# A change to a kernel

A Trainium2 kernel in Tile. Each change is traced through the code before it is run; then its result is given, and at the end why.

## The inputs

From the reference program:

~~~python
D_MODEL = 1024
BATCH = 1
SEQ = 1024
DEPTH = 1
D_INNER = 2 * D_MODEL
D_ATTN = D_INNER // 2
D_SSM = D_INNER - D_ATTN
SB_HEAD_DIM = 64
SB_HEADS = D_ATTN // SB_HEAD_DIM
SSM_HEAD_DIM = 64
SSM_HEADS = D_SSM // SSM_HEAD_DIM
SSM_GROUPS = 2
SSM_STATE = 128
CONV_WIDTH = 4
SSD_CHUNK = 128
Q_BLOCK = 128
NORM_EPS = 1e-6
D_XBC = D_SSM + 2 * SSM_GROUPS * SSM_STATE
D_PROJ = 4 * D_ATTN + D_XBC + SSM_HEADS + D_SSM
DT_MIN = 1e-3
DT_MAX = 1e-1
kernel_name = "hybrid_stickbreak_ssd_layer"
_drawn_inputs = setup_inputs
def setup_inputs(seed: int = 0) -> dict:
    key = jax.random.key(seed)
    ks = jax.random.split(key, 16)
    f = jnp.float32
    nrm = jax.random.normal
    x = nrm(ks[0], (BATCH, SEQ, D_MODEL), f)
    c = nrm(ks[1], (BATCH, D_MODEL), f)
    w_ada = nrm(ks[2], (DEPTH, D_MODEL, 3 * D_MODEL), f) * D_MODEL ** -0.5
    b_ada = 0.02 * nrm(ks[3], (DEPTH, 3 * D_MODEL), f)
    norm_in_gain = 1.0 + 0.1 * nrm(ks[4], (DEPTH, D_MODEL), f)
    w_in = nrm(ks[5], (DEPTH, D_MODEL, D_PROJ), f) * D_MODEL ** -0.5
    conv_w = nrm(ks[6], (DEPTH, CONV_WIDTH, D_XBC), f) * CONV_WIDTH ** -0.5
    conv_b = 0.02 * nrm(ks[7], (DEPTH, D_XBC), f)
    dt0 = jnp.exp(jax.random.uniform(ks[8], (DEPTH, SSM_HEADS), f, math.log(DT_MIN), math.log(DT_MAX)))
    dt_bias = dt0 + jnp.log(-jnp.expm1(-dt0))
    a_log = jnp.log(jax.random.uniform(ks[9], (DEPTH, SSM_HEADS), f, 1.0, 16.0))
    d_skip = 1.0 + 0.1 * nrm(ks[10], (DEPTH, SSM_HEADS), f)
    sb_norm_gain = 1.0 + 0.1 * nrm(ks[11], (DEPTH, D_ATTN), f)
    ssm_norm_gain = 1.0 + 0.1 * nrm(ks[12], (DEPTH, D_SSM), f)
    w_out = nrm(ks[13], (DEPTH, D_INNER, D_MODEL), f) * D_INNER ** -0.5
    norm_f_gain = 1.0 + 0.1 * nrm(ks[14], (D_MODEL,), f)
    return {"x": x, "c": c, "w_ada": w_ada, "b_ada": b_ada, "norm_in_gain": norm_in_gain,
            "w_in": w_in, "conv_w": conv_w, "conv_b": conv_b, "dt_bias": dt_bias,
            "a_log": a_log, "d_skip": d_skip, "sb_norm_gain": sb_norm_gain,
            "ssm_norm_gain": ssm_norm_gain, "w_out": w_out, "norm_f_gain": norm_f_gain}
def setup_inputs(seed=0):
    import zlib
    import numpy as np
    out = dict(_drawn_inputs(seed))
    spreads = {}
    factors = {'conv_b': 7.982, 'd_skip': 4.35}
    for name, (base, spread) in spreads.items():
        noise = np.random.default_rng([zlib.crc32(name.encode()), seed]).standard_normal(out[name].shape)
        drawn = base * np.exp(spread * noise) if base else spread * noise
        out[name] = jnp.asarray(drawn.astype(out[name].dtype))
    for name, factor in factors.items():
        out[name] = (out[name] * factor).astype(out[name].dtype)
    return out
~~~

## The kernel

This version passes the check below. Parts that the changes do not touch are left out, as marked.

~~~python
from contextlib import ExitStack, nullcontext
import concourse.bass as bass
import concourse.tile as tile
from concourse import mybir
from concourse.masks import make_identity
from concourse._compat import with_exitstack
F32 = mybir.dt.float32
F32R = mybir.dt.float32r
AF = mybir.ActivationFunctionType
ALU = mybir.AluOpType
AX = mybir.AxisListType
P = 128
S = 1024
D = 1024
KT = 8
TB = 8
HALF = 512
DP = 6672
EPS = 1e-6
C_Q, C_K, C_V, C_Z, C_XBC, C_DT, C_ZS = 0, 1024, 2048, 3072, 4096, 5632, 5648
@with_exitstack
def hybrid_layer_kernel(
# ... lines 23 to 40 left out
):
    nc = tc.nc
    pinned = [False]
    def K(ins):
        return tc.keep_in_program_order(ins) if pinned[0] else ins
    class Engine:
        def __init__(self, eng):
            self.eng = eng
        def __getattr__(self, name):
            op = getattr(self.eng, name)
            return lambda *args, **kw: K(op(*args, **kw))
    V, A, G, SP = Engine(nc.vector), Engine(nc.scalar), Engine(nc.gpsimd), Engine(nc.sync)
    T = nc.tensor
    cp = ctx.enter_context(tc.tile_pool(name="cp", bufs=1))
    hp = ctx.enter_context(tc.tile_pool(name="hp", bufs=1))
    wp = ctx.enter_context(tc.tile_pool(name="wp", bufs=2))
    sp = ctx.enter_context(tc.tile_pool(name="sp", bufs=2))
    op = ctx.enter_context(tc.tile_pool(name="op", bufs=2))
    dr = ctx.enter_context(tc.tile_pool(name="dr", bufs=1, space=bass.MemoryType.DRAM))
    pj = ctx.enter_context(tc.tile_pool(name="pj", bufs=2, space=bass.MemoryType.PSUM))
    pz = ctx.enter_context(tc.tile_pool(name="pz", bufs=4, space=bass.MemoryType.PSUM))
    pt = ctx.enter_context(tc.tile_pool(name="pt", bufs=1, space=bass.MemoryType.PSUM))
    pv = ctx.enter_context(tc.tile_pool(name="pv", bufs=1, space=bass.MemoryType.PSUM))
    uid = [0]
    def mk(pool, tag, shape, dtype=F32, bufs=None):
        uid[0] += 1
        kw = {} if bufs is None else {"bufs": bufs}
        return pool.tile(shape, dtype, tag=tag, name=f"{tag}_{uid[0]}", **kw)
    def const(name, shape, dtype=F32):
        return cp.tile(shape, dtype, tag=name, name=name)
    def big(dtype=F32):
        return mk(sp, "big", [P, S], dtype, bufs=8)
    def duo(dtype=F32):
        return mk(sp, "be", [P, 2, S], dtype, bufs=4)
    def bank(pool, tag):
        return mk(pool, tag, [P, HALF])
# ... lines 77 to 80 left out
    rows = mk(sp, "cbm", [P, 2, P], bufs=2)[:, 0, :]
    pinned[0] = True
    A.dma_start(rows[0:8, :], c.rearrange("o (k p) -> (o k) p", p=P))
    A.dma_start(rows[8:24, :], b_ada[:, 0:2048].rearrange("o (k p) -> (o k) p", p=P))
# ... lines 85 to 99 left out
    V.tensor_scalar_mul(cact, cact, 0.5)
    G.affine_select(out=tri, in_=ones, compare_op=ALU.is_ge, fill=0.0, base=0,
                    pattern=[[1, P]], channel_multiplier=-1)
    late_at = {}
# ... lines 104 to 116 left out
    def late_consts():
        tmp4, dsk, dtb, alog = (late_at[n] for n in ("tmp4", "dsk", "dtb", "alog"))
        trigt = tmp4[:, 0, :]
        G.affine_select(out=trigt, in_=ones, compare_op=ALU.is_gt, fill=0.0, base=0,
                        pattern=[[-1, P]], channel_multiplier=1)
        dsk_rows = tmp4[0:8, 2, :]
# ... lines 123 to 137 left out
    def run(gen):
        for _ in gen:
            pass
    def chain(*gens):
        for g_ in gens:
            yield from g_
    def weave(*parts, until_first=False):
        live = [[g_, tot, 0.0] for g_, tot in parts]
        head = live[0]
        while live if not until_first else head in live:
            it = min(live, key=lambda z: z[2] / z[1])
            try:
                it[2] += next(it[0])
            except StopIteration:
                live.remove(it)
    left = [0.0]
    h_hi, h_lo = [None] * KT, [None] * KT
    def wraw(tag="raw"):
        return mk(wp, tag, [P, 544], bufs=2)
    n_pair = [0]
    def wpair(n):
        i = n_pair[0] % 4
        n_pair[0] += 1
        hi, lo = (mk(wp, f"{tag}{i}", [P, 544], F32R, bufs=1) for tag in ("whi", "wlo"))
        return hi[:, :n], lo[:, 32:32 + n] if n == HALF else lo[:, :n]
    def split(raw, n, room=None):
        hi, lo = room or wpair(n)
        if pinned[0]:
            V.tensor_copy(hi, raw[:, :n])
        else:
            A.copy(hi, raw[:, :n])
        V.tensor_tensor(lo, raw[:, :n], hi.bitcast(F32), op=ALU.subtract)
        return hi, lo
    def load_f(col, tag="raw"):
        return [load_piece(("f", col, g), tag) for g in range(2)]
    def split_f(halves):
        return [split(raw, HALF) for raw in halves]
    pieces, ready, raws, asked = [], [], [], []
    at = {"split": 0, "wide": 0, "done": 0}
    row, stored = {}, set()
    def load_piece(piece, tag="raw"):
        kind, a, g = piece[0], piece[1], piece[2]
        raw = wraw(tag)
# ... lines 181 to 196 left out
    def load_upto(n):
        while len(raws) < min(len(pieces), n):
            asked.append(clock[0])
            raws.append(load_piece(pieces[len(raws)]))
    def ahead(now=False):
        n = at["split"]
        if n == len(pieces):
            return False
        load_upto(n + 1)
        if clock[0] < asked[n] + 3.5 and not now:
            return False
        kind, a, g = pieces[n][0], pieces[n][1], pieces[n][2]
        raw = raws[n]
        if kind in "gb":
            sl = slice(g * HALF, (g + 1) * HALF)
            if kind == "b":
                gate = row["sum"][0:1, sl]
                V.tensor_tensor(gate, gate, raw[0:1, :], op=ALU.add)
            elif a == 0:
                if g == 0:
                    row["sum"] = mk(sp, "sq", [P, S], bufs=2)
                V.tensor_scalar_mul(row["sum"][:, sl], raw, cact[:, 0:1])
            else:
                V.scalar_tensor_tensor(row["sum"][:, sl], raw, cact[:, a:a + 1], row["sum"][:, sl],
                                       op0=ALU.mult, op1=ALU.add)
        else:
            if at["wide"] - at["done"] == 5:
                return False
            room = [mk(sp, "st", [P, HALF], F32R, bufs=2) for _ in range(2)] if at["wide"] % 5 == 4 else None
            ready.append(split(raw, HALF, room))
            at["wide"] += 1
        at["split"] += 1
        after(2.0, lambda: load_upto(n + 3))
        return True
    def take(n):
        while len(ready) < n:
            assert ahead(True)
        got = ready[:n]
        del ready[:n]
        return got
    def used(n=1):
        at["done"] += n
    def mm_f(ps, wts, k, b):
        ws = slice(k % 4 * P, (k % 4 + 1) * P)
        whi, wlo = wts[k // 4]
        for n, (w, h) in enumerate(((whi, h_hi[k]), (whi, h_lo[k]), (wlo, h_hi[k]))):
            K(T.matmul(ps, w[:, ws], h[:, b * HALF:(b + 1) * HALF],
                       start=(k == 0 and n == 0), stop=(k == KT - 1 and n == 2)))
    def inproj_f(col, evac, between=None):
        wts = take(2) if pinned[0] else split_f(load_f(col))
        for b in range(2):
            ps = bank(pj, "pj")
            for k in range(KT):
                mm_f(ps, wts, k, b)
                if pinned[0]:
                    ahead()
                    if b and k % 4 == 3:
                        used()
                left[0] = 0.7 * (KT - 1 - k)
                yield 0.7
            evac(b, ps)
            if between:
                yield between(b)
    def inproj_v(vc, with_dt, v_tiles, dt_raw, extra=None):
        n = 272 if with_dt else 256
        wts = {}
        if not with_dt:
            for q, (whi, wlo) in enumerate(take(4)):
                for k in range(2):
                    wts[2 * q + k] = (whi, wlo, slice(k * n, (k + 1) * n))
        else:
            for k0 in range(0, KT, 2):
                raw = wraw()
                rv = raw[:, :2 * n].rearrange("p (k f) -> p k f", f=n)
# ... lines 271 to 278 left out
        for i in range(TB):
            ps = bank(pj, "pj")
            ts_ = slice(i * P, (i + 1) * P)
            for k in range(KT):
                whi, wlo, ws = wts[k]
                K(T.matmul(ps[:, :n], h_hi[k][:, ts_], whi[:, ws], start=(k == 0), stop=False))
                K(T.matmul(ps[:, :n], h_hi[k][:, ts_], wlo[:, ws], start=False, stop=False))
                if i == 0 and extra:
                    extra(ps[:, n:n + TB], k)
                K(T.matmul(ps[:, :n], h_lo[k][:, ts_], whi[:, ws], start=False, stop=(k == KT - 1)))
                if not with_dt:
                    ahead()
                    if i == TB - 1 and k % 2:
                        used()
                if k == 3:
                    left[0] = 1.4
                    yield 1.4
            if i == 0 and extra:
                extra(ps[:, n:n + TB], KT)
            for j in range(2):
                A.copy(v_tiles[j][:, i * P:(i + 1) * P], ps[:, j * P:(j + 1) * P])
            if with_dt:
                A.copy(dt_raw[:, i, :], ps[:, 256:272])
            left[0] = 0.0
            yield 1.4
    def v_alloc():
        return [mk(sp, "v", [P, S], bufs=3) for _ in range(2)]
    xt = [None] * TB
    ssq = const("ssq", [P, TB])
    cact32 = mk(sp, "st", [P, 8, 32], bufs=2)
    V.memset(cact32, 0.0)
    V.tensor_copy(cact32[:, :, 0:1], cact.unsqueeze(2))
    def load_x(i):
        xt[i] = big()
        SP.dma_start(xt[i], x[0, i * P:(i + 1) * P, :])
    HOMES = (("hl", range(0, 4)), ("hl", range(4, 8)), ("bc", None), ("be", None))
    aws = {}
    def load_ada(c_):
        tag, at_ = HOMES[c_]
        tiles_ = []
        for n in range(4):
            if tag == "hl":
                t_ = hp.tile([P, S], F32, tag=f"hl{at_[n]}", name=f"aw{c_}_{n}")
# ... lines 322 to 333 left out
        aws[c_] = tiles_
    w_raw, w_hi, w_lo = [None] * KT, [None] * KT, [None] * KT
    spare = []
    def load_w4(k):
        if k >= 6:
            w_raw[k] = wraw()[:, :HALF]
        else:
            if k % 2 == 0:
                spare.append(mk(sp, "v", [P, 2, HALF], bufs=3))
            w_raw[k] = spare[-1][:, k % 2]
        SP.dma_start(w_raw[k], w_in[0][k * P:(k + 1) * P, C_XBC:C_XBC + HALF])
    w_far = {}
    def split_w4(k, eng=None):
        if k < 4:
            w_hi[k], w_lo[k] = wpair(HALF)
# ... lines 349 to 359 left out
    def split_lo(k):
        V.tensor_tensor(w_lo[k], w_raw[k], w_hi[k].bitcast(F32), op=ALU.subtract)
# ... lines 362 to 378 left out
    def norm_sq(i):
        junk = mk(op, "om", [P, 1028], bufs=2)
        A.activation(junk[:, :S], xt[i], AF.Square, accum_out=ssq[:, i:i + 1])
    def norm_rt(i):
        A.activation(rstd[:, i:i + 1], ssq[:, i:i + 1], AF.Sqrt, scale=1.0 / D, bias=eps_t[:, 0:1])
        V.reciprocal(rstd[:, i:i + 1], rstd[:, i:i + 1])
    def norm_by(i, c0=0, c1=S):
        V.tensor_scalar_mul(xt[i][:, c0:c1], xt[i][:, c0:c1], rstd[:, i:i + 1])
    def norm_x(i):
        norm_sq(i), norm_rt(i), norm_by(i)
    sums = mk(sp, "th", [P, 2, HALF], bufs=1)
    pas = {}
    def ada_mm(c_, n=0, last=True):
        if n == 0:
            pas[c_] = bank(pj, "pj")
        for q in range(4):
            K(T.matmul(pas[c_][32 * q:32 * q + 32, :], cact32[:, 4 * n + q, :],
                       aws[c_][2 * n + q // 2][:, q % 2].rearrange("p s f -> p (s f)"),
                       start=(n == 0), stop=last))
    def ada_sum(c_, kks=range(4, 8), join=True):
        acc_ = sums[:, c_ % 2]
        for kk in kks:
            aw_ = aws[c_][kk // 2][:, kk % 2].rearrange("p s f -> p (s f)")
            if kk == 4:
                V.tensor_scalar_mul(acc_, aw_, cact[:, kk:kk + 1])
            else:
                V.scalar_tensor_tensor(acc_, aw_, cact[:, kk:kk + 1], acc_, op0=ALU.mult, op1=ALU.add)
        if join:
            V.tensor_tensor(acc_, acc_, pas[c_], op=ALU.add)
    def ada_turn(c_):
        pa = bank(pj, "pj")
        for n in range(4):
            K(T.matmul(pa[:, n:n + 1], sums[:, c_ % 2, n * P:(n + 1) * P], ones[:, 0:1], start=True, stop=True))
        return pa
    def ada_add(c_, pa):
        k2 = slice(2 * c_, 2 * c_ + 2)
        V.tensor_tensor(shc[:, k2], pa[:, 0:2], cols[:, 8 + 2 * c_:10 + 2 * c_], op=ALU.add)
        V.tensor_tensor(gsc[:, k2], pa[:, 2:4], cols[:, 16 + 2 * c_:18 + 2 * c_], op=ALU.add)
        V.scalar_tensor_tensor(gsc[:, k2], gsc[:, k2], 1.0, cols[:, 24 + 2 * c_:26 + 2 * c_],
                               op0=ALU.add, op1=ALU.mult)
    hfs = duo()
    n_mod = [0]
    def turn_x(k, hb, ptt=None, qs=range(4)):
        if ptt is None:
            ptt = bank(pt, "pt") if n_mod[0] % 2 else bank(pv, "pv")
            n_mod[0] += 1
        for q in qs:
            K(T.transpose(ptt[:, q * P:(q + 1) * P], xt[hb * 4 + q][:, k * P:(k + 1) * P], ident))
        return ptt
    def h_full(k, hb, ptt, c0=0, c1=HALF, full_v=False):
        if hb == 0 and c0 == 0:
            h_hi[k] = hp.tile([P, S], F32R, tag=f"hh{k}", name=f"hh{k}")
            h_lo[k] = hp.tile([P, S], F32R, tag=f"hl{k}", name=f"hl{k}")
        sl = slice(hb * HALF + c0, hb * HALF + c1)
# ... lines 433 to 439 left out
        hf_at[k, hb, c0] = hf
    def h_low(k, hb, ptt=None, c0=0, c1=HALF):
        sl = slice(hb * HALF + c0, hb * HALF + c1)
        V.tensor_tensor(h_lo[k][:, sl], hf_at.pop((k, hb, c0)), h_hi[k][:, sl].bitcast(F32), op=ALU.subtract)
    def modulate(k, hb, ptt=None, c0=0, c1=HALF, full_v=False):
        ptt = turn_x(k, hb) if ptt is None else ptt
        h_full(k, hb, ptt, c0, c1, full_v)
        h_low(k, hb, ptt, c0, c1)
    hf_at = {}
    us = []
    def mm_h(k, hb, fs_=range(4), c0=0, c1=HALF):
        sl = slice(hb * HALF + c0, hb * HALF + c1)
# ... lines 452 to 455 left out
        for f, n in todo:
            if k == 0 and n == 0 and c0 == 0:
                acc[f] = bank(pz, "pz")
            w, h = terms[n]
            K(T.matmul(acc[f][:, c0:c1], w[:, f * P:(f + 1) * P], h[:, sl],
                       start=(k == 0 and n == 0 and c0 == 0), stop=(k == KT - 1 and n == 2)))
            if k == KT - 1 and n == 2:
                if hb == 0:
                    us.append(conv_buf(f >= 2))
                conv_in(us[f], hb, acc[f])
    def conv_in(u, b, ps):
        A.copy(u[:, 3 + b * HALF:3 + (b + 1) * HALF], ps)
    def conv_buf(wide=False):
        u = duo().rearrange("p u s -> p (u s)") if wide else mk(op, "om", [P, 1028], bufs=2)
        G.memset(u[:, 0:3], 0.0)
        return u
    acc = {}
    def fillers(n):
        pf = bank(pz, "pz")
        for _ in range(n):
            K(T.matmul(pf[:, :P], ident, ident, start=True, stop=True))
    fillers(6)
    norm_x(0)
    ada_mm(0, 0, False)
    pts = [bank(pv, "pv"), bank(pt, "pt")]
    def turn_pair(i):
        for k in range(2):
            turn_x(k, 0, pts[k], (i,))
# ... lines 484 to 515 left out
    modulate(0, 0, pts[0], *half[1])
    ada_sum(1, (5,), False)
    modulate(1, 0, pts[1], *half[1])
    ada_sum(1, (6, 7))
    mm_h(0, 0, range(4), *half[1])
    for c_ in range(1, 4):
# ... lines 522 to 534 left out
        if c_ < 3:
            ada_mm(c_ + 1)
            mid = (0, 0, 1, 3)[c_ + 1]
            ada_sum(c_ + 1, range(4, 4 + mid - 1), False)
            if c_ == 1:
                split_lo(k + 3)
            modulate(k + 2, 0, pts[0])
            ada_sum(c_ + 1, (3 + mid,), False)
            modulate(k + 3, 0, pts[1])
            ada_sum(c_ + 1, range(4 + mid, 8))
# ... lines 545 to 553 left out
    mm_h(7, 0, (0, 1))
    modulate(0, 1, full_v=True)
    norm_by(6, 256), norm_by(7, 256)
    mm_h(7, 0, (2, 3))
    modulate(1, 1, full_v=True)
    mm_h(0, 1, (0, 1))
    modulate(2, 1)
# ... lines 561 to 565 left out
    trigt, acT, dtb, dcol, cw, aneg = late_consts()
    pinned[0] = False
    def conv_post(j, u, dst):
        A.activation(dst, u[:, 3:3 + S], AF.Identity, scale=cw[:, 36 + j:37 + j], bias=cw[:, 48 + j:49 + j])
        for tap in range(2, -1, -1):
            V.scalar_tensor_tensor(dst, u[:, tap:tap + S], cw[:, 12 * tap + j:12 * tap + j + 1],
                                   dst, op0=ALU.mult, op1=ALU.add)
        th = mk(sp, "th", [P, S], bufs=1)
        A.activation(th, dst, AF.Tanh)
        V.scalar_tensor_tensor(dst, th, 1.0, dst, op0=ALU.add, op1=ALU.mult)
    def conv_tile(j, dst):
        box = []
        def evac(b, ps):
            if b == 0:
                box.append(conv_buf())
            conv_in(box[0], b, ps)
        yield from inproj_f(C_XBC + j * P, evac)
        conv_post(j, box[0], dst)
    u_d = dr.tile([KT, P, S], F32, tag="u_d", name="u_d")
    y_d = dr.tile([KT, P, S], F32, tag="y_d", name="y_d")
    sq_s = mk(sp, "sq", [P, S], bufs=2)
    xs = [None] * 8
    Cg, Bg = [None, None], [None, None]
    for j in range(4):
        xs[j] = big()
# ... lines 591 to 593 left out
    dt_raw = tmp3[:, 3, :].rearrange("p (i h) -> p i h", h=16)
    run(inproj_v(0, True, v_cur, dt_raw))
    def xs_tiles(js):
        for j in js:
            xs[j] = big()
            yield from conv_tile(j, xs[j])
    def bc_tiles(g):
        Cg[g] = mk(sp, "bc", [P, S], bufs=4)
        yield from conv_tile(10 + g, Cg[g])
        Bg[g] = mk(sp, "bc", [P, S], bufs=4)
        yield from conv_tile(8 + g, Bg[g])
    dt_f = dt_raw.rearrange("p i h -> p (i h)")
    V.tensor_tensor(dt_raw, dt_raw, dtb.unsqueeze(1).broadcast_to([P, TB, 16]), op=ALU.add)
# ... lines 607 to 612 left out
    V.tensor_tensor(ex, ex, den, op=ALU.mult)
    usq = den
    V.tensor_tensor(usq, ex, ex, op=ALU.mult)
    ser = tmp3[:, 2, :]
    NT = 10
    V.tensor_scalar(ser, usq, 1.0 / (2 * NT + 1), 1.0 / (2 * NT - 1), op0=ALU.mult, op1=ALU.add)
    for n in range(NT - 2, -1, -1):
        V.tensor_tensor(ser, ser, usq, op=ALU.mult)
        V.tensor_scalar_add(ser, ser, 1.0 / (2 * n + 1))
    V.tensor_tensor(ser, ser, ex, op=ALU.mult)
    dt_t = const("dt_t", [P, TB, 16])
    dt_tf = dt_t.rearrange("p i h -> p (i h)")
    V.tensor_scalar(dt_tf, dt_f, 0.0, None, op0=ALU.max)
    V.scalar_tensor_tensor(dt_tf, ser, 2.0, dt_tf, op0=ALU.mult, op1=ALU.add)
    ld = tmp3[:, 1, :].rearrange("p (i h) -> p i h", h=16)
    ldf = ld.rearrange("p i h -> p (i h)")
    V.tensor_tensor(ld, dt_t, aneg.unsqueeze(1).broadcast_to([P, TB, 16]), op=ALU.mult)
    pr = bank(pt, "pt")
    K(T.matmul(pr[:, 0:P], tri, ldf, start=True, stop=True))
    K(T.matmul(pr[:, P:2 * P], trigt, ldf, start=True, stop=True))
    K(T.matmul(pr[:, 2 * P:3 * P], ldf, tri, start=True, stop=True))
    acum = const("acum", [P, TB, 16])
    V.tensor_copy(acum.rearrange("p i h -> p (i h)"), pr[:, 0:P])
# ... lines 636 to 638 left out
    acT_d = dr.tile([P, P], F32, tag="acT_d", name="acT_d")
    A.dma_start(acT_d, acT)
    run(bc_tiles(0))
    def ssd_group(g):
        Ct, Bt = Cg[g], Bg[g]
        st = None
        hs = slice(8 * g, 8 * g + 8)
        def load_abc(ch):
            am = duo().rearrange("p u (h t) -> p u h t", t=P)
            r0 = ch * 16 + 8 * g
            A.dma_start(am[:, 0], acT_d[r0:r0 + 8, :].unsqueeze(0).broadcast_to([P, 8, P]))
            return am
        ams = [load_abc(0), load_abc(1)]
        decay = None
        for ch in range(TB):
            ts_ = slice(ch * P, (ch + 1) * P)
# ... lines 655 to 665 left out
            pc = bank(pt, "pt")
            K(T.matmul(pc[:, 0:P], Bt[:, ts_], Ct[:, ts_], start=True, stop=True))
            K(T.transpose(pc[:, P:2 * P], Bt[:, ts_], ident))
            cbm = mk(sp, "cbm", [P, 2, P], bufs=2)
# ... lines 670 to 683 left out
            for j in range(4):
                for e in range(2):
                    h = 2 * j + e
                    po = py[64 * e:64 * e + 64, j * P:(j + 1) * P]
                    K(T.matmul(po, xd[:, 0, h, :], m[:, h, :], start=True, stop=(ch == 0)))
                if ch > 0:
                    for e in range(2):
                        h = 2 * j + e
                        po = py[64 * e:64 * e + 64, j * P:(j + 1) * P]
                        K(T.matmul(po, st[:, h, :], abc[:, h, :], start=False, stop=True))
            for j in range(4):
                jj = 4 * g + j
                V.scalar_tensor_tensor(xs[jj][:, ts_], xs[jj][:, ts_], dcol[:, jj:jj + 1],
                                       py[:, j * P:(j + 1) * P], op0=ALU.mult, op1=ALU.add)
            if ch < TB - 1:
                V.tensor_tensor(xd[:, 1], xd[:, 0],
                                dte[:, ch, hs].unsqueeze(2).broadcast_to([P, 8, 64]), op=ALU.mult)
                pst = bank(pv, "pv")
                K(T.matmul(pst, cbm[:, 1, :], xd[:, 1].rearrange("p h r -> p (h r)"), start=True, stop=True))
                nst = mk(sp, "st", [P, 8, 64], bufs=2)
                psv = pst.rearrange("p (h r) -> p h r", r=64)
                if ch == 0:
                    V.tensor_copy(nst, psv)
                else:
                    V.tensor_tensor(nst, st, cd.unsqueeze(2).broadcast_to([P, 8, 64]), op=ALU.mult)
                    V.tensor_tensor(nst, nst, psv, op=ALU.add)
                st = nst
            yield 3.4
    def gate_ssm(j):
        box = []
        def evac(b, ps):
            if b == 0:
                box.append(mk(sp, "th", [P, S], bufs=1))
            th, sl = box[0], slice(b * HALF, (b + 1) * HALF)
            A.activation(th[:, sl], ps, AF.Tanh, scale=0.5)
            V.scalar_tensor_tensor(th[:, sl], th[:, sl], 1.0, ps, op0=ALU.add, op1=ALU.mult)
            V.tensor_tensor(xs[j][:, sl], xs[j][:, sl], th[:, sl], op=ALU.mult)
        yield from inproj_f(C_ZS + j * P, evac)
        if pinned[0]:
            after(4.0, lambda: gated(j))
        else:
            gated(j)
    def gated(j):
        if not pinned[0]:
            if j == 0:
                A.activation(sq_s, xs[j], AF.Square)
            else:
                sq = mk(op, "om", [P, 1028], bufs=2)[:, :S]
                A.activation(sq, xs[j], AF.Square)
                V.tensor_tensor(sq_s, sq_s, sq, op=ALU.add)
            A.activation(xs[j], xs[j], AF.Copy, scale=cols[:, 100 + j:101 + j])
            SP.dma_start(u_d[j], xs[j])
            return
        sq = mk(sp, "th", [P, S], bufs=1) if sq_a_box else mk(sp, "sq", [P, S], bufs=2)
        def square(sl):
            A.activation(sq[:, sl], xs[j][:, sl], AF.Square)
            V.tensor_tensor(sq_s[:, sl], sq_s[:, sl], sq[:, sl], op=ALU.add)
        def gain(sl):
            A.activation(xs[j][:, sl], xs[j][:, sl], AF.Copy, scale=cols[:, 100 + j:101 + j])
        for b in range(2):
            sl = slice(b * HALF, (b + 1) * HALF)
            after(1.5 * b, lambda sl=sl: square(sl))
            after(3.0 + 1.5 * b, lambda sl=sl: gain(sl))
        after(6.0, lambda: SP.dma_start(u_d[j], xs[j]))
    def row_rstd(sq, eps_i, name):
        pr_ = bank(pt, "pt")
        for i in range(TB):
            K(T.matmul(pr_[:, i:i + 1], sq[:, i * P:(i + 1) * P], ones[:, 0:1], start=True, stop=True))
        r = const(name, [P, TB])
        A.copy(r, pr_[:, 0:TB])
        A.activation(r, r, AF.Sqrt, scale=1.0 / D, bias=eps_t[:, eps_i:eps_i + 1])
        V.reciprocal(r, r)
        return r
    clock = [0.0]
    events, late = [], {"A": [], "V": []}
    credit = {"A": 0.0, "V": 0.0}
    RATE = {"A": 1.1, "V": 0.8}
    def after(delay, fn):
        events.append((clock[0] + delay, fn))
    def pop(q):
        _, fn = late[q].pop(0)
        fn()
    def tick(us):
        clock[0] += us
        for q in "AV":
            credit[q] = credit[q] + us * RATE[q] if late[q] else 0.0
            while late[q] and credit[q] >= 0.0:
                credit[q] -= late[q][0][0]
                pop(q)
        for ev in sorted((e for e in events if e[0] <= clock[0]), key=lambda e: e[0]):
            events.remove(ev)
            ev[1]()
    def flush(q, upto):
        while not upto():
            pop(q)
            credit[q] = min(credit[q], 0.0)
    sq_a_box = []
    def qk(p, box):
        parts = []
        def evac(b, ps):
            if b == 0:
                parts.extend((big(F32R), big(F32R)))
            hi, lo = parts[-2:]
            sl = slice(b * HALF, (b + 1) * HALF)
            A.copy(hi[:, sl], ps)
            if pinned[0]:
                full = mk(sp, "th", [P, S], bufs=1)[:, sl]
                A.copy(full, ps)
                V.tensor_tensor(lo[:, sl], full, hi[:, sl].bitcast(F32), op=ALU.subtract)
            else:
                V.tensor_tensor(lo[:, sl], ps, hi[:, sl].bitcast(F32), op=ALU.subtract)
        for base in (C_Q, C_K):
            yield from inproj_f(base + p * P, evac, gate_row if p == 7 and base == C_Q else None)
        box[p] = parts
    zgs = {}
    def zgate_evac(p):
        def evac(b, ps):
            if b == 0:
                zgs[p] = mk(sp, "bc", [P, S], bufs=4)
            zg = zgs[p][:, b * HALF:(b + 1) * HALF]
            A.activation(zg, ps, AF.Sigmoid)
            V.scalar_tensor_tensor(zg, zg, cols[:, 92 + p:93 + p], ps, op0=ALU.mult, op1=ALU.mult)
        return evac
    def zgate(p):
        yield from inproj_f(C_Z + p * P, zgate_evac(p))
    GROUPS = {7: ((7, 0, 512, 0, 0), (7, 512, 512, 1, 0)), 6: ((6, 0, 512, 0, 0), (6, 512, 384, 1, 0)),
              5: ((5, 0, 512, 0, 0), (5, 512, 256, 1, 0), (1, 0, 256, 1, 256)),
              4: ((4, 0, 384, 0, 0), (4, 384, 256, 1, 0), (0, 0, 128, 1, 256)),
              3: ((3, 0, 512, 0, 0), (2, 0, 384, 1, 0))}
    ROUND = (("s", 7, 0), ("t", 3, -1), ("t", 2, -1), ("v", 2, -1), ("s", 6, 0), ("t", 7, 0),
             ("s", 5, 0), ("t", 6, 0), ("v", 6, 0), ("s", 4, 0), ("t", 5, 0), ("t", 1, 0),
             ("s", 3, 0), ("t", 4, 0), ("v", 4, 0), ("f", 0, 0), ("t", 0, 0), ("v", 0, 0))
    def place(p, i):
        return (tiles[p, i // 2], 0) if i > 1 else (tiles[p, 2], 6 * P)
    tiles, pav = {}, {}
    seq = {"made": 0, "scanned": [], "weights": set()}
    def scores(p, g):
        qh, ql, kh, kl = box[p]
        flush("A", lambda: not late["A"])
        n_ = seq["made"]
        flush("V", lambda: len(seq["scanned"]) >= n_ - 1)
        seq["made"] += 1
        if g % 2:
            tiles[p, g // 2] = [duo(), duo()]
        oms = [mk(op, "om", [P, 1028], bufs=2), mk(sp, "bc", [P, S], bufs=4)]
        parts = []
        zs = [[bank(pz, "pz") for _ in range(2)] for _ in range(2)]
        for i, c0, cw_, b, z0 in GROUPS[g]:
            mw = max(cw_, 256)
            for n, (a, k_) in enumerate(((qh, kh), (qh, kl), (ql, kh))):
                for e in range(2):
                    r = slice(64 * e, 64 * e + 64)
                    K(T.matmul(zs[b][e][:, z0:z0 + mw], a[r, i * P:(i + 1) * P], k_[r, c0:c0 + mw],
                               start=(n == 0), stop=(n == 2)))
            parts.append((i, c0, cw_, [z[:, z0:z0 + cw_] for z in zs[b]]))
        off = {i: 0 if i == g else (g + 1) * P for i, _, _, _ in parts}
        def sigmoids(i, c0, cw_, z, e):
            W = (i + 1) * P
            last = c0 + cw_ == W
            tl, x0 = place(p, i)
            be, om = tl[e][:, i % 2, x0:x0 + W], oms[e][:, off[i] + c0:off[i] + c0 + cw_]
            A.activation(om, z[:, :cw_], AF.Sigmoid, scale=-0.125)
            A.activation(be[:, c0:c0 + cw_ - last], z[:, :cw_ - last], AF.Sigmoid, scale=0.125)
            if last:
                late["V"].append((0.75 + 1.9e-3 * (W - P), lambda: scan(i, e)))
                late["V"].append((0.25 + 0.95e-3 * W, lambda: weights(i, e)))
        def scan(i, e):
            W = (i + 1) * P
            om = oms[e][:, off[i]:off[i] + W]
            diag, rest = om[:, W - P:W][:, ::-1], om[:, 0:W - P][:, ::-1]
            V.tensor_tensor_scan(diag, diag, ident[:, ::-1], 0.0, op0=ALU.mult, op1=ALU.max)
            if i:
                V.tensor_tensor_scan(rest, rest, rest, om[:, W - P:W - P + 1],
                                     op0=ALU.mult, op1=ALU.bypass)
        def weights(i, e):
            W = (i + 1) * P
            tl, x0 = place(p, i)
            be, om = tl[e][:, i % 2, x0:x0 + W], oms[e][:, off[i]:off[i] + W]
            V.memset(be[:, W - 1:W], 0.0)
            V.tensor_tensor(be[:, :W - 1], be[:, :W - 1], om[:, 1:W], op=ALU.mult)
            seq["weights"].add((p, i, e))
            if e == 1 and i == parts[-1][0]:
                seq["scanned"].append((p, g))
        for e in range(2):
            for i, c0, cw_, zs in parts:
                cost = 0.3 + 1.6e-3 * cw_
                late["A"].append((cost, lambda i=i, c0=c0, cw_=cw_, z=zs[e], e=e: sigmoids(i, c0, cw_, z, e)))
        tick(1.8)
    def turned(p, i):
        banks = [(e, j0, min(i + 1, j0 + 4)) for e in range(2) for j0 in range(0, i + 1, 4)]
        while banks:
            wide = sum(b[2] - b[1] for b in banks[:2]) > 4
            while wide and side_left() and left[0] >= 0.0 and not 1.3 < left[0] < 3.6:
                side_step()
            n = 1 if wide and left[0] < 0.0 else 2
            go, banks = banks[:n], banks[n:]
            for e, _, _ in go:
                if (p, i, e) not in seq["weights"]:
                    flush("A", lambda: (p, i, e) in seq["weights"] or not late["A"])
                    flush("V", lambda: (p, i, e) in seq["weights"])
            room, used_, copies = bank(pt, "pt"), 0, []
            for e, j0, j1 in go:
                tl, x0 = place(p, i)
                be = tl[e][:, i % 2, x0:x0 + (i + 1) * P]
                if used_ + j1 - j0 > 4:
                    room, used_ = bank(pj, "pj"), 0
                for j in range(j0, j1):
                    K(T.transpose(room[:, (used_ + j - j0) * P:(used_ + j - j0 + 1) * P],
                                  be[:, j * P:(j + 1) * P], ident))
                copies.append((be[:, j0 * P:j1 * P], room[:, used_ * P:(used_ + j1 - j0) * P]))
                used_ += j1 - j0
            for to, from_ in copies:
                A.copy(to, from_)
            tick(0.11 * sum(j1 - j0 for _, j0, j1 in go))
            fill(sum(0.5 + 0.1 * (j1 - j0) for _, j0, j1 in go), True)
    def values(p, i0):
        (tl, x0), hb, q0 = place(p, i0), i0 // 4, i0 % 4
        if i0 in (6, 0):
            pav[p] = bank(pv, "pv")
        for j in range(i0 + 2):
            u = int(j > i0)
            for e in range(2):
                K(T.matmul(pav[p][64 * e:64 * e + 64, (q0 + u) * P:(q0 + 2) * P],
                           vs[p][:, j * P + 64 * e:j * P + 64 * e + 64],
                           tl[e][:, u:2, x0 + j * P:x0 + (j + 1) * P], start=(j == 0), stop=(j > i0)))
        tick(0.2 * i0 + 0.4)
        if i0 in (6, 0):
            return
        sl = slice(hb * HALF, (hb + 1) * HALF)
        if p == 0 and hb == 1:
            sq_a_box.append(mk(sp, "sq", [P, S], bufs=2))
        sq_a = sq_a_box[0]
        if p == 0:
            A.activation(sq_a[:, sl], pav[p], AF.Square)
        else:
            sq = mk(sp, "th", [P, S], bufs=1)
            A.activation(sq[:, sl], pav[p], AF.Square)
            V.tensor_tensor(sq_a[:, sl], sq_a[:, sl], sq[:, sl], op=ALU.add)
        V.tensor_tensor(zgs[p][:, sl], pav[p], zgs[p][:, sl], op=ALU.mult)
        if hb == 0:
            after(3.0, lambda: (SP.dma_start(y_d[p], zgs[p]), stored.add(p)))
    def gate_row(b):
        gate = row["sum"][:, b * HALF:(b + 1) * HALF]
        pg = bank(pj, "pj")
        K(T.matmul(pg, ones, gate, start=True, stop=True))
        A.copy(gate, pg)
        return 1.1
    def outproj(w_h, w_l, evac, first=None):
        yt = take(2)
        for b in range(2):
            ps = first if first is not None and b == 0 else bank(pj, "pj")
            sl = slice(b * HALF, (b + 1) * HALF)
            for k in range(KT):
                yh, yl = yt[k // 4]
                ks = slice(k % 4 * P, (k % 4 + 1) * P)
                for n, (y, w) in enumerate(((yh, w_h), (yh, w_l), (yl, w_h))):
                    K(T.matmul(ps, y[:, ks], w(k, b), start=(k == 0 and n == 0), stop=(k == KT - 1 and n == 2)))
                ahead()
                if b and k % 4 == 3:
                    used()
                left[0] = 0.7 * (KT - 1 - k)
                yield 0.7
            evac(sl, ps)
    t2_d = dr.tile([TB, P, D], F32, tag="t2_d", name="t2_d")
    wo_h, wo_l = [None] * KT, {}
    wa_h, wa_l = [None] * KT, [None] * KT
    hooks = {}
    def turn():
        wts = take(2)
        left[0] = -1.0
        pss = [bank(pj, "pj") for _ in range(2)]
        RATE["V"] = 0.35
        raw = {}
        def load_half(g, tile_):
            for q in range(4):
                t = tile_(q)
                for u in range(2):
                    raw[2 * q + u, g] = t[:, u]
                    r0 = 1024 + (2 * q + u) * P
                    SP.dma_start(t[:, u], w_out[0][r0:r0 + P, g * HALF:(g + 1) * HALF])
        def split_w(k, g, lo_eng):
            hi = wo_h[k][:, g * HALF:(g + 1) * HALF]
            if k % 2 == 0:
                n = k // 2 + (0 if g else 4)
                wo_l[k // 2, g] = hp.tile([P, 2, HALF], F32R, tag=f"hl{n}", name=f"wol{k}_{g}")
            lo = wo_l[k // 2, g][:, k % 2]
            A.copy(hi, raw[k, g])
            lo_eng.tensor_tensor(lo, raw[k, g], hi.bitcast(F32), op=ALU.subtract)
        def split_late(k):
            if wo_h[k] is None:
                after(0.9, lambda: split_late(k))
            else:
                split_w(k, 1, V)
        def second():
            load_half(1, lambda q: mk(sp, "big", [P, 2, HALF], bufs=8))
            for k in range(KT):
                after(3.5 + 0.8 * k, lambda k=k: split_late(k))
        hooks["second"] = second
        for g, b in ((0, 0), (1, 0), (0, 1), (1, 1)):
            for q in range(4):
                K(T.matmul(pss[b], wts[g][0][:, q * P:(q + 1) * P], h_lo[4 * g + q][:, b * HALF:(b + 1) * HALF],
                           start=(g == 0 and q == 0), stop=False))
                if q % 2:
                    ahead()
                    yield 0.47
            if (g, b) == (0, 1):
                load_half(0, lambda q: hp.tile([P, 2, HALF], F32, tag=f"hl{q}", name=f"wor{q}"))
        for k, b in [(k, b) for k in range(6) for b in range(2)] + [(6, 0), (7, 0), (6, 1), (7, 1)]:
            for n in range(2):
                K(T.matmul(pss[b], wts[k // 4][n][:, k % 4 * P:(k % 4 + 1) * P],
                           h_hi[k][:, b * HALF:(b + 1) * HALF], start=False, stop=(k == KT - 1 and n == 1)))
            ahead()
            if b:
                wo_h[k] = hp.tile([P, S], F32R, tag=f"hh{k}", name=f"woh{k}")
                split_w(k, 0, V)
                if k % 4 == 3:
                    used()
            yield 0.47
            if k == KT - 1:
                zgate_evac(7)(b, pss[b])
        RATE["V"] = 0.8
        left[0] = 0.0
    def split_wout(raw, hi, lo):
        for g in range(2):
            sl = slice(g * HALF, (g + 1) * HALF)
            A.copy(hi[:, sl], raw[:, sl])
            V.tensor_tensor(lo[:, sl], raw[:, sl], hi[:, sl].bitcast(F32), op=ALU.subtract)
    def out_ssm():
        x_at = {}
        def load_x2(i):
            x_at[i] = big() if i < 2 else mk(sp, "v", [P, S], bufs=3)
            SP.dma_start(x_at[i], x[0, i * P:(i + 1) * P, :])
        for i in range(TB):
            t3 = []
            def evac(sl, ps):
                if not t3:
                    t3.append(mk(sp, "v", [P, S], bufs=3))
                V.scalar_tensor_tensor(t3[0][:, sl], ps, rstds["s"][:, i:i + 1], row["sum"][:, sl],
                                       op0=ALU.mult, op1=ALU.mult)
            yield from outproj(lambda k, b: wo_h[k][:, b * HALF:(b + 1) * HALF],
                               lambda k, b: wo_l[k // 2, b][:, k % 2], evac, None if i else bank(pz, "pz"))
            if not x_at:
                load_x2(i)
            t2 = x_at.pop(i)
# ... lines 1028 to 1032 left out
    rstds = {}
    def v_next(p):
        tl = v_alloc()
        vs[p], vs[p + 1] = tl
        yield from inproj_v(p // 2, False, tl, None, rows_s if p == 2 else None)
    def rows_s(cols_, k):
        if k < KT:
            K(T.matmul(cols_[:, k:k + 1], sq_s[:, k * P:(k + 1) * P], ones[:, 0:1], start=False, stop=False))
            return
        r = rstds["s"] = const("r_s", [P, TB])
        A.copy(r, cols_)
        A.activation(r, r, AF.Sqrt, scale=1.0 / D, bias=eps_t[:, 1:2])
        V.reciprocal(r, r)
    SIDES = (("z0", "g4", "g5", "g6", "g7", "q1"), ("z1", "q2", "v2"), ("z2", "q3", "z3"), ("q4", "v4"),
             ("z4", "q5", "z5"), ("q6", "v6"), ("z6", "q7", "t7"), ("o",))
    COST = {"z": 11.2, "g": 11.2, "q": 22.4, "v": 22.4, "t": 11.3, "o": 36.0}
    gates = [("g", k, g) for k in range(KT) for g in range(2)] + [("b", 0, 0), ("b", 0, 1)]
    gens, totals = [], []
    for p, side in enumerate(SIDES):
        todo = []
        for job in side:
            what, n = job[0], int(job[1:] or 0)
            todo.append({"z": lambda n=n: zgate(n), "g": lambda n=n: gate_ssm(n), "q": lambda n=n: qk(n, box),
                         "v": lambda n=n: v_next(n), "t": turn,
                         "o": out_ssm}[what])
            starts = {"z": [C_Z + n * P], "t": [C_Z + n * P], "g": [C_ZS + n * P],
                      "q": [C_Q + n * P, C_K + n * P]}.get(what, [])
            for col in starts:
                pieces += [("f", col, g) for g in range(2)]
                if 2 <= p <= 5:
                    pieces += gates[:1 + (what == "z")]
# ... lines 1064 to 1068 left out
        gens.append(todo)
        totals.append(sum(COST[job[0]] for job in side))
    pieces += [("y", i, g, u_d) for i in range(TB) for g in range(2)]
    pieces += [("y", i, g, y_d) for i in range(TB) for g in range(2)]
# ... lines 1073 to 1077 left out
    load_upto(2)
    ahead(True), ahead(True)
    pinned[0] = True
    def side_all():
        for p, todo in enumerate(gens):
            for job in todo:
                for cost in job():
                    yield p, cost / totals[p], cost
    side = side_all()
    done, upto = [0.0], [0.1]
    def side_left():
        return done[0] < len(SIDES) - 0.2
    def side_step():
        p, share, cost = next(side)
        done[0] = max(done[0], p) + share
        tick(cost)
    def count(what, i):
        if what == "s":
            return 4.0
        if what in "vf":
            return 0.0
        return 2 * sum(0.5 + 0.1 * (min(i + 1, j0 + 4) - j0) for j0 in range(0, i + 1, 4))
    PER_PAIR = sum(count(what, i) for what, i, _ in ROUND)
    raw_a = [None] * KT
    def load_a(k, raw):
        raw_a[k] = raw
        SP.dma_start(raw, w_out[0][k * P:(k + 1) * P, :])
    def split_a(k, lo):
        wa_l[k] = lo()
        split_wout(raw_a[k], wa_h[k], wa_l[k])
    def front():
        for k in range(4):
            load_a(k, big())
            wa_h[k] = big(F32R)
            after(6.0 + 2.0 * k, lambda k=k: split_a(k, lambda: big(F32R) if k else
                                                     mk(sp, "bc", [P, S], F32R, bufs=4)))
    def back(k, late=0.0):
        raw, hi = duo(), duo(F32R)
        wa_h[k], wa_h[k + 1] = hi[:, 0], hi[:, 1]
        lo = []
        def place(n):
            if k == 4:
                return mk(sp, "bc", [P, S], F32R, bufs=4) if n else big(F32R)
            if not lo:
                lo.append(duo(F32R))
            return lo[0][:, n]
        for n in range(2):
            after(2.0 + late, lambda n=n: load_a(k + n, raw[:, n]))
            after(8.0 + late + 2.0 * n, lambda n=n: split_a(k + n, lambda: place(n)))
    def fill(share, least=False):
        upto[0] += share / PER_PAIR
        if least and done[0] >= upto[0]:
            side_step()
        while done[0] < upto[0]:
            side_step()
    for p in range(9):
        for what, i, before in ROUND:
            if not 0 <= p + before < 8:
                continue
            if what == "v":
                values(p + before, i)
            elif what == "t":
                turned(p + before, i)
            elif what == "f":
                fill(1.0)
            else:
                while p not in box:
                    side_step()
                scores(p, i)
                fill(4.0 if i != 3 else 3.0)
            if (p, what, i) == (6, "f", 0):
                while "second" not in hooks:
                    side_step()
                hooks["second"]()
                while done[0] < 7.0 + 5.7 / totals[7]:
                    side_step()
                upto[0] = done[0]
            if (p, what, i) == (7, "f", 0):
                front()
            if (p, what, i) == (7, "v", 0):
                back(4, 8.0)
            if p == 8 and what == "v":
                back(6)
    def more(us):
        left = us
        for _, _, cost in side:
            tick(cost)
            left -= cost
            if left <= 0:
                return
    more(8.0)
# ... lines 1169 to 1173 left out
    def load_t2(i):
        t2 = mk(op, "om", [P, 1028], bufs=2)[:, :S]
        SP.dma_start(t2, t2_d[i])
        return t2
    def run_ticking(gen):
        for cost in gen:
            tick(cost)
    t2s = {0: load_t2(0)}
    for i in range(TB):
# ... lines 1183 to 1186 left out
        if i < TB - 1:
            t2s[i + 1] = load_t2(i + 1)
            def evac(sl, ps):
                V.scalar_tensor_tensor(r[:, sl], ps, r_a[:, i:i + 1], row["sum"][:, sl],
                                       op0=ALU.mult, op1=ALU.mult)
                V.tensor_tensor(r[:, sl], r[:, sl], t2[:, sl], op=ALU.add)
            run_ticking(outproj(lambda k, b: wa_h[k][:, b * HALF:(b + 1) * HALF],
                                lambda k, b: wa_l[k][:, b * HALF:(b + 1) * HALF], evac))
            def finish(r=r, sq=sq, fi=fi, i=i):
                V.reciprocal(fi, fi)
                V.scalar_tensor_tensor(r, r, fi, gf_b, op0=ALU.mult, op1=ALU.mult)
                after(3.0, lambda: SP.dma_start(out[0, i * P:(i + 1) * P, :], r))
# ... lines 1199 to 1205 left out
        for n, (c0, c1) in enumerate(cuts):
            ps = bank(pj, "pj")
            for k in range(KT):
                yh, yl = yt[k // 4]
                ks = slice(k % 4 * P, (k % 4 + 1) * P)
                for m, (y, w) in enumerate(((yh, wa_h[k]), (yh, wa_l[k]), (yl, wa_h[k]))):
                    K(T.matmul(ps[:, :c1 - c0], y[:, ks], w[:, c0:c1],
                               start=(k == 0 and m == 0), stop=(k == KT - 1 and m == 2)))
                tick(0.7)
            sl = slice(c0, c1)
# ... lines 1216 to 1234 left out
_INS = ["x", "c", "w_ada", "b_ada", "norm_in_gain", "w_in", "conv_w", "conv_b", "dt_bias", "a_log",
        "d_skip", "sb_norm_gain", "ssm_norm_gain", "w_out", "norm_f_gain"]
_OUTS = [((1, S, D), "float32")]
def kernel(**inputs):
    import numpy as _np
    import concourse.bacc as _bacc
    import concourse.tile as _tile
    from concourse import mybir as _mybir
    from concourse.bass_utils import run_bass_kernel_spmd as _run
    nc = _bacc.Bacc("TRN2", target_bir_lowering=False, num_devices=1)
    arrays, args = {}, []
    for name in _INS:
        a = _np.ascontiguousarray(inputs[name])
        arrays[f"in_{name}_dram"] = a
        args.append(nc.dram_tensor(f"in_{name}_dram", a.shape, _mybir.dt.from_np(a.dtype), kind="ExternalInput").ap())
    for i, (shape, dtype) in enumerate(_OUTS):
        dt = _mybir.dt.from_np(_np.dtype(dtype))
        args.append(nc.dram_tensor(f"out_{i}_dram", shape, dt, kind="ExternalOutput").ap())
    with _tile.TileContext(nc, schedule_with_timeline_sim=True) as tc:
        hybrid_layer_kernel(tc, *args)
    r = _run(nc, [arrays], core_ids=[0])
# ... lines 1256 to 1258 left out
~~~

## The check

Each version is built for the chip and then run in the instruction-level simulator with its race detector on. The run must end, and the outputs must be finite and agree with the reference within bounds. A version can fail by a data race, a semaphore race, a deadlock, NaN or inf, wrong values, a read of memory that it has not written, or a refusal by the build. The simulator fills memory that was never written with NaN and refuses most reads of bytes that still belong to an earlier tile. Tile gives a tile its slot at its first write; tiles of one tag take their slots in the order in which the code first writes them, while other ready work may be reordered; a deadlock over slots is found when the kernel is built.

## Change 1, to the kernel above

~~~diff
--- before.py
+++ after.py
@@ -150,7 +150,7 @@
                 it[2] += next(it[0])
             except StopIteration:
                 live.remove(it)
-    left = [0.0]
+    left, slow = [0.0], [False]
     h_hi, h_lo = [None] * KT, [None] * KT
     def wraw(tag="raw"):
         return mk(wp, tag, [P, 544], bufs=2)
@@ -242,7 +242,7 @@
         for n, (w, h) in enumerate(((whi, h_hi[k]), (whi, h_lo[k]), (wlo, h_hi[k]))):
             K(T.matmul(ps, w[:, ws], h[:, b * HALF:(b + 1) * HALF],
                        start=(k == 0 and n == 0), stop=(k == KT - 1 and n == 2)))
-    def inproj_f(col, evac, between=None):
+    def inproj_f(col, evac, between=None, by_v=False):
         wts = take(2) if pinned[0] else split_f(load_f(col))
         for b in range(2):
             ps = bank(pj, "pj")
@@ -252,7 +252,7 @@
                     ahead()
                     if b and k % 4 == 3:
                         used()
-                left[0] = 0.7 * (KT - 1 - k)
+                left[0], slow[0] = 0.7 * (KT - 1 - k), by_v
                 yield 0.7
             evac(b, ps)
             if between:
@@ -291,7 +291,7 @@
                     if i == TB - 1 and k % 2:
                         used()
                 if k == 3:
-                    left[0] = 1.4
+                    left[0], slow[0] = 1.4, False
                     yield 1.4
             if i == 0 and extra:
                 extra(ps[:, n:n + TB], KT)
@@ -718,7 +718,7 @@
             A.activation(th[:, sl], ps, AF.Tanh, scale=0.5)
             V.scalar_tensor_tensor(th[:, sl], th[:, sl], 1.0, ps, op0=ALU.add, op1=ALU.mult)
             V.tensor_tensor(xs[j][:, sl], xs[j][:, sl], th[:, sl], op=ALU.mult)
-        yield from inproj_f(C_ZS + j * P, evac)
+        yield from inproj_f(C_ZS + j * P, evac, by_v=True)
         if pinned[0]:
             after(4.0, lambda: gated(j))
         else:
@@ -805,7 +805,7 @@
             V.scalar_tensor_tensor(zg, zg, cols[:, 92 + p:93 + p], ps, op0=ALU.mult, op1=ALU.mult)
         return evac
     def zgate(p):
-        yield from inproj_f(C_Z + p * P, zgate_evac(p))
+        yield from inproj_f(C_Z + p * P, zgate_evac(p), by_v=True)
     GROUPS = {7: ((7, 0, 512, 0, 0), (7, 512, 512, 1, 0)), 6: ((6, 0, 512, 0, 0), (6, 512, 384, 1, 0)),
               5: ((5, 0, 512, 0, 0), (5, 512, 256, 1, 0), (1, 0, 256, 1, 256)),
               4: ((4, 0, 384, 0, 0), (4, 384, 256, 1, 0), (0, 0, 128, 1, 256)),
@@ -873,7 +873,7 @@
         banks = [(e, j0, min(i + 1, j0 + 4)) for e in range(2) for j0 in range(0, i + 1, 4)]
         while banks:
             wide = sum(b[2] - b[1] for b in banks[:2]) > 4
-            while wide and side_left() and left[0] >= 0.0 and not 1.3 < left[0] < 3.6:
+            while wide and side_left() and left[0] >= 0.0 and not 1.3 < left[0] < (2.9 if slow[0] else 3.6):
                 side_step()
             n = 1 if wide and left[0] < 0.0 else 2
             go, banks = banks[:n], banks[n:]
@@ -941,7 +941,7 @@
                 ahead()
                 if b and k % 4 == 3:
                     used()
-                left[0] = 0.7 * (KT - 1 - k)
+                left[0], slow[0] = 0.7 * (KT - 1 - k), True
                 yield 0.7
             evac(sl, ps)
     t2_d = dr.tile([TB, P, D], F32, tag="t2_d", name="t2_d")
@@ -1045,7 +1045,7 @@
         V.reciprocal(r, r)
     SIDES = (("z0", "g4", "g5", "g6", "g7", "q1"), ("z1", "q2", "v2"), ("z2", "q3", "z3"), ("q4", "v4"),
              ("z4", "q5", "z5"), ("q6", "v6"), ("z6", "q7", "t7"), ("o",))
-    COST = {"z": 11.2, "g": 11.2, "q": 22.4, "v": 22.4, "t": 11.3, "o": 36.0}
+    COST = {"z": 11.2, "g": 11.2, "q": 22.4, "v": 22.4, "t": 11.3, "o": 44.0}
     gates = [("g", k, g) for k in range(KT) for g in range(2)] + [("b", 0, 0), ("b", 0, 1)]
     gens, totals = [], []
     for p, side in enumerate(SIDES):
@@ -1139,12 +1139,12 @@
             elif what == "t":
                 turned(p + before, i)
             elif what == "f":
-                fill(1.0)
+                fill(2.0)
             else:
                 while p not in box:
                     side_step()
                 scores(p, i)
-                fill(4.0 if i != 3 else 3.0)
+                fill(4.0 if i != 3 else 2.0)
             if (p, what, i) == (6, "f", 0):
                 while "second" not in hooks:
                     side_step()
~~~

### Trace

1. The diff, in order.
 - `left, slow = [0.0], [False]`: adds a Python flag, no tile.
 - `inproj_f` gains `by_v` and sets `slow[0]`; `inproj_v` sets it False; `gate_ssm` and `zgate` pass True; `outproj` sets True.
 - `turned`: the stop window becomes `1.3 < left[0] < 2.9` when slow. It touches the interleaving of `pj`/`pt` banks.
 - `COST["o"]` goes from 36.0 to 44.0. It touches `totals[7]`, hence the side pace in the last rounds and the `5.7 / totals[7]` limit.
 - `fill(1.0)` becomes `fill(2.0)` at "f", and `fill` after group 3 goes from 3.0 to 2.0.
 No new instruction or shape appears. Only emission order moves, and that matters because `K` keeps each engine in program order.

2. `slow`. `left` takes 4.9, 4.2, 3.5, 2.8, 2.1, 1.4, 0.7, 0. The old window stops at 3.5, the new one at 2.8 for slow jobs. Does `turned` then find a `pj` bank? The running projection holds one of two; the previous bank's evacuation was emitted before this one began. `room` is copied within the same `turned`, and `turn` sets `left[0] = -1.0`, giving `n = 1`, so it never asks for a third. This closes.

3. The two `fill` amounts. The round's s and f fills were 16+3+1 = 20 and are now 16+2+2 = 20. The t shares sum to 19.2, so `PER_PAIR` is 39.2 and each round still adds 1.0. Between group 3 and "f" the side lags by 1/39.2. `values(p, 4)` runs there and reads `zgs[p]`; z4 and z6 come first in sides 4 and 6, and z3 and z5 come a side early, so these are filled in time. This closes.

4. `COST["o"]`: where does side 7 start? Side 6 yields 11.2 + 22.4 + 2·1.1 (`gate_row`) + 24·0.47 = 47.08 against 44.9, so `done` is 7.04855 when "o" begins. At (6,"f") the loop runs to 7 + 5.7/44 = 7.12955 with 0.7/44 = 0.015909 per step: five steps give 7.12810, six give 7.14401. Before: limit 7.15833, step 0.019444, also six steps, to 7.16522. The `fill` of t0 adds 0.0306 and reaches eight steps in both versions. The first `pz` bank of `out_ssm` and `scores(7, 7)` therefore meet as before.

5. Are `y_d` pieces loaded before pair 7 is stored? At the end of p = 8, `upto` is 7.14401 + (1.2+39.2+3.4)/39.2 = 8.26135, which is 76.23, so 77 steps. The 15th `u_d` piece can be split only after ten `used()`, at step 81, and its `load_upto(n + 3)` follows 2.0 later: 4.1 after the end of v2. The store runs at 3.0. The order holds. Inside `load_piece` the lines are left out.

6. `front` and `back` schedule by `after`, in the clock that side steps advance. `back(4, 8.0)` is called after v0 of p = 7, at T0. Its events are loads at T0+10 (`2.0 + late`) and splits of k=4 at T0+16 and k=5 at T0+18. `back(6)` is called after v2 of p = 8, at T1: loads T1+2, splits of k=6 at T1+8 and k=7 at T1+10. What is T1−T0?
 - t3: `tick` 0.88, then `fill(1.8, True)`; t2: `tick` 0.66, then `fill(1.6, True)`; v2: `tick` 0.8. Together 2.34 plus side steps of 0.7. `side_left()` is false here since `done` exceeds 7.8.
 - Before: `upto` 8.19583 is 59.003, so 60 steps; the end 8.28257 is 63.46, so 64. Four steps: T1−T0 = 2.34+2.8 = 5.14.
 - After: `upto` 8.17462 is 70.78, so 71 steps; the end is 77. Six steps: 2.34+4.2 = 6.54.
 Steps 72 to 77 lie inside the fifth output tile (steps 65 to 80), so the left-out end of `out_ssm` adds nothing between them.

7. Which slots do these use? `duo` has tag "be", `bufs=4`. Tiles of pair 7: `tiles[7, 3]` is last read by v6, `tiles[7, 2]` by v0, `tiles[7, 1]` by v2. All four slots are free after v2. `back(4)` writes a raw duo and a hi duo, its lo parts going to "big" and "bc"; `back(6)` writes raw, hi and lo duos. That is five duos for four slots, so one raw must be finished before the fifth first write.
 - Before: raw6 at T0+7.14, raw4 at 10, hi6 and lo6 at 13.14, the k=7 split at 15.14 (last read of raw6), hi4 at 16. hi4 follows the release of raw6.
 - After: raw6 at T0+8.54, raw4 at 10, hi6 and lo6 at 14.54, hi4 at T0+16, the k=7 split at T0+16.54. hi4 now precedes the last read of raw6.

8. Can hi4 find a slot? At T0+16 raw6 still has its second half to split, raw4 both halves, and hi6/lo6 are final weights read by the later output projection. All four are live. hi4's first write is `A.copy(hi[:, sl], raw[:, sl])` through `K`. The k=7 split begins with another `A.copy`, emitted later on the same engine. `tick` fires by `sorted(... key=lambda e: e[0])`, so even one common tick keeps 16 before 16.54.

9. Could reordering rescue it? `pinned[0]` is set True before the rounds and A's copies pass through `keep_in_program_order`. The Trainium skill's PSUM page states that the ScalarE queue is strict FIFO. hi4's copy waits for raw6's release; raw6's release waits for the k=7 copy; that copy waits behind hi4's. Freeing raw4 instead needs the k=4 and k=5 splits, which begin with hi4 itself. The left-out lines after `more(8.0)` cannot be judged; 8.4 has passed there, T0+14.94, before either event.

10. Weighing. The flag, the fills and the `y_d` order close. The new "o" cost moves `back(6)` past the six-microsecond limit that its last split needs against `back(4)`, giving a slot cycle on "be" independent of run-time timing, to be found when the kernel is built. The forecast is a deadlock; the remaining doubt is the exact step count and the unseen lines.

Verdict before the run: it deadlocks (chance of passing: 12 in 100).

### Result

The version deadlocked.

~~~text
DeadlockException: Deadlock detected!
Tile be_1335_9115 (needed by I-9281, InstTensorCopy from kernel.py::51) is waiting for a slot of tag 'be' of pool 'sp' (bufs=4); all of that tag's slots are held by be_1334_9114, be_1348_9187, be_1349_9188, be_1359_9254.
Tile raw_1367_9313 (needed by I-9314, InstDMACopy from kernel.py::51) is waiting for a slot of tag 'raw' of pool 'wp' (bufs=2); all of that tag's slots are held by raw_1350_9192, raw_1356_9231.
Tile pj_1373_9353 (needed by I-9354, InstMatmult from kernel.py::940) is waiting for a slot of tag 'pj' of pool 'pj' (bufs=2); all of that tag's slots are held by pj_1358_9250, pj_1368_9320.
If the tiles on a line above must be live at the same time, raise bufs= for their tag or give some of them another tag.
  line 1253, in kernel: with _tile.TileContext(nc, schedule_with_timeline_sim=True) as tc:
~~~

## Trying a fix

Steps 7 to 9 found it: `be_1334` and `be_1335` are raw4 and hi4 of `back(4, 8.0)`; `be_1348`, `be_1349` and `be_1359` are raw6, hi6 and lo6. hi4's copy at T0+16 precedes the k=7 split at T0+16.54. The `raw` and `pj` waits likely follow from it. The repair must put hi4 after that split.

~~~diff
--- before.py
+++ after.py
@@ -1156,5 +1156,5 @@
                 front()
             if (p, what, i) == (7, "v", 0):
-                back(4, 8.0)
+                back(4, 10.0)
             if p == 8 and what == "v":
                 back(6)
~~~

hi4 is now first written at T0+18, 1.46 after the k=7 split, so raw6 can leave its "be" slot first. Raw4 loads at T0+12 and still precedes hi6 at T0+14.54, so the order of the five duos is the old one. The k=5 split comes at T0+20, while about 39 side steps, 27 microseconds, should still follow `more(8.0)`. The left-out lines there, and a possible second fault hidden by the deadlock, remain the risk. Chance of passing: 80 in 100.

The patched version passed the check.

The pass bears out the order of hi4 after the k=7 split, and shows that no second fault fails the check; the patched version was not run on a chip. The patch cures the fault and keeps every line of the change. The loads and splits of k=4 and k=5 come 2.0 later. The try's "must" is too strict: delaying `back(6)` by more than 3.46, so that raw4 is read for the last time before lo6 is first written, would also fit the four slots by the same count; it was not run. The 39 side steps after `more(8.0)` rested on left-out lines. Delaying `back(4)` by slightly less, or lowering the cost of "o", would be other places to mend.

## Why change 1 failed

The rule comes from `bufs=4` and from the program order that `K` keeps: five duos fit four slots only if one of the two raws is read for the last time before the fifth duo is first written. Here the hi of `back(4)` comes fifth and raw4 is read only after it is written, so the raw of `back(6)` has to be read for the last time before that write. With late 8.0 that holds while T1−T0 is below 6. Before the change four side steps made it 5.14, a margin of 0.86 that no line of the code enforced.

On a chip. The build stops while the instructions are being ordered, so no program exists and nothing reaches a chip.

The trace in hindsight. Steps 6 to 9 decided it, and they hold. The recount agrees: 71 steps after p = 7, then 74 and 77 with the new cost; 60, 62 and 64 before. The side start of 7.04855 and the 39.2 per pair also recount. The first result settles the doubt over the unseen lines after `more(8.0)`: they did not break the cycle. The patched version, whose side steps up to the end of p = 8 are those of the change, passed with the `pz` and `y_d` closings of steps 4 and 5.

To carry over. When a change alters a pacing constant such as a side job's cost, recompute when clock-scheduled callbacks fire relative to each other. Where more tiles of one tag are scheduled than it has slots, check that the last read freeing a slot does not itself wait, through data or an engine's kept program order, behind the write that needs it.
